# A change to a kernel

A Trainium2 kernel in raw Bass. Each change is traced through the code before it is run; then its result is given, and at the end why.

## The inputs

From the reference program:

~~~python
D_MODEL = 1024
BATCH = 1
SEQ = 256
DEPTH = 2
DEC_BATCH = 8
DEC_SEQ = 1
PAST_LEN = 2048
PAGE_SIZE = 128
D_A = D_MODEL // 2
H_A = 4
DK_A = D_A // H_A
DV_A = D_A // H_A
D_B = D_MODEL // 2
NB_B = 4
BS_B = D_B // NB_B
CONV_W = 4
RG_C = 8.0
H_C = 4
D_C = D_MODEL // 2
DK_C_TOT = D_MODEL // 4
DK_C = DK_C_TOT // H_C
DV_C = D_C // H_C
GATE_RANK = 16
GLA_TAU = 16.0
CHUNK = 64
FFN_DIM = 2816
N_SUB = 3
EPS = 1e-6
IN_SPLITS = (D_A, D_A, D_A, D_A, D_B, D_B, DK_C_TOT, DK_C_TOT, D_C, D_C, GATE_RANK, D_MODEL, D_MODEL, D_MODEL)
N_IN = sum(IN_SPLITS)
kernel_name = 'hybrid_hgrn2_rglru_gla_macaron_adaln_step'
_drawn_inputs = setup_inputs
def setup_inputs(seed: int = 0) -> dict:
    key = jax.random.key(seed)
    ks = iter(jax.random.split(key, 40))
    nrm = lambda shape, s: s * jax.random.normal(next(ks), shape, jnp.float32)
    a0 = jax.random.uniform(next(ks), (DEPTH, D_B), jnp.float32, minval=0.9, maxval=0.999)
    return {
        'x_prompt': nrm((BATCH, SEQ, D_MODEL), 1.0),
        'x_sample': nrm((DEC_BATCH, DEC_SEQ, D_MODEL), 1.0),
        'c_prompt': nrm((BATCH, D_MODEL), 1.0),
        'c_sample': nrm((DEC_BATCH, D_MODEL), 1.0),
        'state_hgrn': nrm((DEPTH, DEC_BATCH, H_A, DK_A, DV_A), 1.0),
        'state_conv': nrm((DEPTH, DEC_BATCH, CONV_W - 1, D_B), 1.0),
        'state_rglru': nrm((DEPTH, DEC_BATCH, D_B), 0.5),
        'state_gla': nrm((DEPTH, DEC_BATCH, H_C, DK_C, DV_C), 1.0),
        'w_ada': nrm((DEPTH, D_MODEL, N_SUB * 3 * D_MODEL), D_MODEL ** -0.5),
        'b_ada': nrm((DEPTH, N_SUB * 3 * D_MODEL), 0.02),
        'norm_gain': 1.0 + nrm((DEPTH, N_SUB, D_MODEL), 0.02),
        'w_ffn_in': nrm((DEPTH, 2, D_MODEL, 2 * FFN_DIM), D_MODEL ** -0.5),
        'w_ffn_out': nrm((DEPTH, 2, FFN_DIM, D_MODEL), FFN_DIM ** -0.5),
        'w_in': nrm((DEPTH, D_MODEL, N_IN), D_MODEL ** -0.5),
        'hgrn_lb_logits': nrm((DEPTH, D_A), 0.1),
        'hgrn_norm': 1.0 + nrm((DEPTH, DV_A), 0.02),
        'conv_w': nrm((DEPTH, CONV_W, D_B), CONV_W ** -0.5),
        'conv_b': nrm((DEPTH, D_B), 0.02),
        'rg_wa': nrm((DEPTH, NB_B, BS_B, BS_B), BS_B ** -0.5),
        'rg_ba': nrm((DEPTH, D_B), 0.02),
        'rg_wx': nrm((DEPTH, NB_B, BS_B, BS_B), BS_B ** -0.5),
        'rg_bx': nrm((DEPTH, D_B), 0.02),
        'rg_lambda': jnp.log(a0) - jnp.log1p(-a0),
        'gla_w_alpha': nrm((DEPTH, GATE_RANK, DK_C_TOT), GATE_RANK ** -0.5),
        'gla_b_alpha': nrm((DEPTH, DK_C_TOT), 0.02),
        'gla_norm': 1.0 + nrm((DEPTH, DV_C), 0.02),
        'w_br_a': nrm((DEPTH, D_A, D_MODEL), D_A ** -0.5),
        'w_br_b': nrm((DEPTH, D_B, D_MODEL), D_B ** -0.5),
        'w_br_c': nrm((DEPTH, D_C, D_MODEL), D_C ** -0.5),
        'w_out': nrm((DEPTH, D_MODEL, D_MODEL), D_MODEL ** -0.5),
        'final_norm': 1.0 + nrm((D_MODEL,), 0.02),
    }
def setup_inputs(seed=0):
    import zlib
    import numpy as np
    out = dict(_drawn_inputs(seed))
    spreads = {}
    factors = {'hgrn_norm': 4.955,
     'conv_b': 2.745,
     'rg_ba': 8.0,
     'rg_bx': 7.784,
     'gla_b_alpha': 4.283,
     'gla_norm': 5.151,
     'final_norm': 2.765}
    for name, (base, spread) in spreads.items():
        noise = np.random.default_rng([zlib.crc32(name.encode()), seed]).standard_normal(out[name].shape)
        drawn = base * np.exp(spread * noise) if base else spread * noise
        out[name] = __import__('jax').numpy.asarray(drawn.astype(out[name].dtype))
    for name, factor in factors.items():
        out[name] = (out[name] * factor).astype(out[name].dtype)
    return out
~~~

## The kernel

This version passes the check below. Parts that the changes do not touch are left out, as marked.

~~~python
import concourse.bass as bass
from concourse import mybir
from contextlib import ExitStack
F = mybir.dt.float32
FR = mybir.dt.float32r
I32 = mybir.dt.int32
ACT = mybir.ActivationFunctionType
ALU = mybir.AluOpType
P = 128
D = 1024
KT = D // P
T, NB = 256, 8
NT = T + NB
NL = 2
FFN = 2816
FT = FFN // P
H = 4
EPS = 1e-6
SLOTS, RAW, LOOK, UC = 4, 6, 3, 1024
WARM = 4
FIRST = 16
FIRST_GROUPS = (range(0, 8), range(8, 11), range(11, 13), range(13, 16))
FIRST_OF = {n: i for i, g in enumerate(FIRST_GROUPS) for n in g}
UW = NT + 10
HY, HM = 8, 8
U_IN, U_OUT, U_MIX = 2 * FT, 3 * KT, 82
OUT_K = (8, 8, 6)
BASE = {}
# ... lines 29 to 32 left out
UNITS = _at
def unit_at(l, stage, k):
    return l * UNITS + BASE[stage] + k
MIX_ADA = (10, 16, 29, 44, 53, 71)
ADA_BLOCKS = [(0, 1), (0, 0)]
ADA_FIRST = {}
def plan_ada():
    for l in range(NL):
        for stage, places, blocks in (
                ("in0", (11, 20, 29, 38), [(l, 2), (l, 3)]),
                ("out0", (3, 11), [(l, 4)]),
                ("mix", MIX_ADA, [(l, 5), (l, 6), (l, 7)]),
                ("in1", (11, 20, 29, 38), [(l, 8), (l + 1, 0)]),
                ("out1", (3, 11), [(l + 1, 1)])):
            blocks = [b for b in blocks if b[0] < NL]
            for n, place in enumerate(places[:2 * len(blocks)]):
                ADA_FIRST[(l, stage, place)] = 8 * len(ADA_BLOCKS) + 4 * n
            ADA_BLOCKS.extend(blocks)
plan_ada()
def ada_done(l, stage, place):
    n = ADA_FIRST.get((l, stage, place))
    return None if n is None or n % 8 == 0 else n // 8
def load_order():
    groups = {unit_at(l, stage, place) + LOOK: n for (l, stage, place), n in ADA_FIRST.items()}
    out = []
    for n in range(NL * UNITS):
        out.append(("m", n))
        if n in groups:
            out += [("a", groups[n] + i) for i in range(4)]
    return out
LOADS = load_order()
LOAD_AT = {load: c for c, load in enumerate(LOADS)}
AT = {'ca': 9, 'alpha': 11, 'A_vT': 14, 'A_sT': 16, 'C_sT': 30, 'C_vT': (32, 34), 'A_out': 50, 'C_out': 56, 'A_kT': 59, 'A_S': 63, 'C_kT': 68, 'C_S': 70, 'tailT': 73, 'kv': (23, 25, 36, 41, 44, 48), 'so': (24, 28, 38, 44, 47, 52), 'st': (14, 17, 33, 37, 44, 48)}
EARLY_AT = {'A_abs': 7, 'A_ln': 9, 'A_ls': 9, 'A_exp': 10, 'A_k': 11, 'A_f': 10, 'C_z': 10, 'C_ln': 15, 'C_ls': 16, 'C_f': 19, 'conv': (9, 10, 14, 15), 'conv_hi': 18, 'conv_lo': 19, 'A_qs': 15, 'C_qs': 17}
HEAD_AT = {'A': {'sq': 51, 'ms': 52, 'root': 54, 'inverse': 54, 'spread': (55, 56), 'scaled': (56, 58), 'high': 59, 'low': 59}, 'C': {'sq': 57, 'ms': 59, 'root': 62, 'inverse': 62, 'spread': (64, 67), 'scaled': (64, 67), 'high': 67, 'low': 67}}
C_AQ, C_AF, C_AI, C_AG, C_BX, C_BG = 0, 512, 1024, 1536, 2048, 2560
C_CQ, C_CK, C_CV, C_CG, C_CA, C_MA, C_MB, C_MC = 3072, 3328, 3584, 4096, 4608, 4624, 5648, 6672
# ... lines 70 to 88 left out
MIX = mixer_units()
assert len(MIX) == U_MIX
COLS = dict(f=C_AF, q=C_AQ, i=C_AI, cq=C_CQ, ck=C_CK, cv=C_CV, bx=C_BX, bg=C_BG, cg=C_CG, ag=C_AG,
            ma=C_MA, mb=C_MB, mc=C_MC)
BY_ACT = {"bg", "wa", "wx", "ma", "mb", "mc", "i", "cq", "ck", "cv"}
def mixer_groups():
    out = []
    for u, (kind, what, j) in enumerate(MIX):
        e = "A" if what in BY_ACT else "V"
        if kind in ("in", "out"):
            out.append((e, what, j, u))
        elif kind == "rg":
            out += [(e, what, n, u) for n in range(4)]
        elif kind == "br":
            out += [(e, "br" + what, 2 * j + n, u) for n in range(2)]
        out += [("V", "so", i, u) for i in (4, 5) if AT["so"][i] == u]
    return out
MG = mixer_groups()
GI = {(what, j): n for n, (_, what, j, _) in enumerate(MG)}
def early(l, f):
    return HY if (l, f) != (0, 0) else 0
EV, G_BASE = "", {}
# ... lines 111 to 120 left out
def ev_count(e, g):
    return EV[:g].count(e)
def last_on_bank(b):
    return max(n for n in range(len(MG)) if n % 3 == b)
U_GROUPS = (range(0, 4), range(4, 7), range(7, 8))
U_END = {g[-1]: i for i, g in enumerate(U_GROUPS)}
U_LAST = {t: g[-1] for g in U_GROUPS for t in g}
def u_tile_at(b, t):
    return b * (KT + 3) + t + sum(e < t for e in U_END)
def u_group_at(b, i):
    return u_tile_at(b, U_GROUPS[i][-1]) + 1
U_AT = {13: 0, 14: 1, 15: 2, 16: 3, 17: 4, 18: 5, 20: 6}
SCRATCH = 4096
PC = dict(gain=0, convw=24, convb=40, rba=44, rbx=48, lam=52, glab=56, hnorm=58, gnorm=59, lb=60,
          fnorm=68, bada=76, low=148, oml=152, nsp=156, nsp2=160)
NPAR = 164
LEVELS = [0, 1, 2, 4, 8, 16, 32, 64, 128]
PE_LV = {'A': (17, 20, 24, 28, 31, 33, 38, 43, 45), 'C': (24, 30, 34, 37, 41, 43, 47, 50, 54)}
RG_AT = {'tanh': 22, 'gate': 25, 'exp': 26, 'square': 28, 'scaled': 30, 'root': 29, 'u': 32, 'scan': 32, 'y': 35, 'high': 37, 'low': 37}
BATCHES = [("A", 0), ("A", 1), ("A", 2), ("A", 3), ("C", 0), ("C", 1)]
def trunk(nc, x_prompt, x_sample, c_prompt, c_sample, state_hgrn, state_conv, state_rglru, state_gla,
# ... lines 142 to 145 left out
    with ctx:
        def sem(name):
            return ctx.enter_context(nc.semaphore(name))
        def sb(name, shape, dt=F, c=ctx):
            return c.enter_context(nc.sbuf_tensor(name, shape, dt))
# ... lines 151 to 162 left out
        ident = sb("ident", [P, P])
        ones = sb("ones", [P, T])
        mask = sb("mask", [P, 8, P])
        rstd = sb("rstd", [P, 1, UW])
# ... lines 167 to 174 left out
        VTA = sb("VTA", [P, 2, 512])
# ... lines 176 to 195 left out
        XB = sb("XB", [P, 8, NT], c=c2)
        X = {"A": sb("xA", [P, 2, 4, NT], c=c2), "C": sb("xC", [P, 2, 2, NT], c=c2)}
        V = {"A": sb("vA", [P, 4, NT], c=c2), "C": sb("vC", [P, 4, NT], c=c2)}
        GT = {"A": sb("gA", [P, 4, NT], c=c2), "C": sb("gC", [P, 4, NT], c=c2)}
# ... lines 200 to 214 left out
        B, Q, K = {"A": bA, "C": bC}, {"A": qA, "C": qC}, {"A": kA, "C": kC}
        YH = {"a": yH[:, 0:4], "b": yH[:, 4:8], "c": zH[:, 0:4]}
        YL = {"a": yL[:, 0:4], "b": yL[:, 4:8], "c": zL[:, 0:4]}
        flat = lambda t_: t_[:, :, :].rearrange("p k t -> p (k t)")
        O = {"A": Q["A"], "C": V["C"]}
        VT = {"A": VTA, "C": flat(V["A"])[:, 0:D].rearrange("p (t n) -> p t n", t=2)}
        KTT = {"A": flat(K["A"])[:, 0:D].rearrange("p (t n) -> p t n", t=2),
# ... lines 222 to 226 left out
        DEC = {"A": X["A"][:, 1, :, 0:T], "C": X["C"][:, 1, :, 0:T]}
        crow, hrow = X["A"][0:24, 0, 0:2].rearrange("p k t -> p (k t)"), X["A"][0:NB, 1, 0:2].rearrange("p k t -> p (k t)")
        gate_c = [sg[:, 0], sg[:, 1], X["A"][:, 1, 2], X["A"][:, 1, 3], XB[:, 0], XB[:, 1], XB[:, 2], XB[:, 3]]
        BK = [ctx.enter_context(nc.psum_tensor(f"bank{i}", [P, 512], F)) for i in range(8)]
        AUX = BK[4:]
        vd = nc.dram_tensor("v_rows", [NL, 2, H, NB, P], F).ap()
# ... lines 233 to 238 left out
        PER = {}
        S = {}
        def event(name, per=1):
            S[name], PER[name] = sem(name), per
# ... lines 243 to 277 left out
        set_load = [sem(f"set_load{i}") for i in range(3)]
        set_pool, set_pe, set_dve, set_act = (sem(n) for n in ("set_pool", "set_pe", "set_dve", "set_act"))
        fin_dve, fin_act, fin_pe, y_out = (sem(n) for n in ("fin_dve", "fin_act", "fin_pe", "y_out"))
        def wait(eng, name, L, i=0):
            eng.wait_ge(S[name], L * PER[name] + i + 1)
        def bc(ap, shape):
            return ap.broadcast_to(shape)
        def unit(L, stage, k):
            return L * UNITS + BASE[stage] + k
        def raw_of(kind, n):
            return LOAD_AT[(kind, n)] % RAW
        def has_landed(eng, kind, n):
            c = LOAD_AT[(kind, n)]
            eng.wait_ge(landed[c % RAW], (c // RAW + 1) * 16)
        def load(sp, kind, n, dst, src):
            c = LOAD_AT[(kind, n)]
            if c >= RAW:
                was, m = LOADS[c - RAW]
                if was == "m":
                    sp.wait_ge(lo_done, m + 1 + SLOTS)
                else:
                    sp.wait_ge(S["ada_used"], m + 1)
            sp.dma_start(dst, src).then_inc(landed[c % RAW], 16)
        def cols_of(n):
            n %= UNITS
            for stage in ("out0", "out1"):
                if BASE[stage] <= n < BASE[stage] + U_OUT:
                    return OUT_K[(n - BASE[stage]) % 3] * P
            if BASE["mix"] <= n < BASE["mix"] + U_MIX:
                return 512 if MIX[n - BASE["mix"]][0] == "rg" else UC
            return UC
        def split_hi(act, n):
            if n >= NL * UNITS:
                return
            s, r, w = n % SLOTS, raw_of("m", n), cols_of(n)
            has_landed(act, "m", n)
            act.wait_ge(unit_done, n + 1)
            nc.scalar.activation(whi[:, s, 0:w], raw[:, r, 0:w], ACT.Copy).then_inc(hi_done, 1)
        def split_lo(dve, n):
            if n >= NL * UNITS:
                return
            s, r, w = n % SLOTS, raw_of("m", n), cols_of(n)
            dve.wait_ge(hi_done, n + 1)
            nc.vector.tensor_tensor(wlo[:, s, 0:w], raw[:, r, 0:w], whi[:, s, 0:w].bitcast(F),
                                    ALU.subtract).then_inc(lo_done, 1)
        def unit_ready(pe, n):
            pe.wait_ge(lo_done, n + 1 + SLOTS)
        def unit_used(eng, n):
            eng.wait_ge(unit_done, n + 1 + SLOTS)
        def group_done(eng, L, stage, g):
            g += G_BASE[(L, stage)]
            e = EV[g]
            eng.wait_ge(evac[e], ev_count(e, g + 1))
        def u_of(L, sub):
            return (L, sub - 1) if sub else (L - 1, 2)
        def early_of(L, f):
            return 2 * L + f - 1
        def early_tile(k):
            return (sil, hid)[k % 2][:, k // 2 % 2]
        def in_bank(f, k):
            return BK[(k + 3 * f) % 4]
        def mm3(out, s, col, rh, rl, start, stop):
            a, b = whi[:, s, col:col + P], wlo[:, s, col:col + P]
            nc.tensor.matmul(out, a, rh, start=start, stop=False)
            nc.tensor.matmul(out, a, rl, start=False, stop=False)
            return nc.tensor.matmul(out, b, rh, start=False, stop=stop)
        def st_in_count(i):
            return 16 * (i // 2 + 1 + (1 if i >= 4 else 0))
        def evacuated(eng, L, what, j):
            group_done(eng, L, "mix", GI[(what, j)])
        def in_mix(b):
            return ADA_BLOCKS[b][1] in (5, 6, 7)
        def ada_bank(b):
            return BK[3] if in_mix(b) else AUX[b % 2]
        ADA_BEFORE = [max((p_ for p_ in range(b) if in_mix(p_) == in_mix(b) and (in_mix(b) or p_ % 2 == b % 2)),
# ... lines 353 to 368 left out
        N_ROWS = sum(len(r) for r in row_src) + NL
        block = ctx.enter_context(nc.Block())
        @block.sync
        def _(sp):
            r3 = lambda ap, k: ap.rearrange("p (k n) -> p k n", k=k)
            def ada_load(n):
                l, k = ADA_BLOCKS[n // 8]
                kt = n % 8
                src = w_ada[l, kt * P:(kt + 1) * P, k * D:(k + 1) * D]
                if n < FIRST:
                    sp.dma_start(first[:, n], src).then_inc(first_in[FIRST_OF[n]], 16)
                else:
                    load(sp, "a", n, raw[:, raw_of("a", n)], src)
            def in_load(L, f, k):
                n = unit(L, f"in{f}", k)
                col = k // 2 * P + (k % 2) * FFN
                load(sp, "m", n, r3(raw[:, raw_of("m", n)], KT),
                     w_ffn_in[L, f, :, col:col + P].rearrange("(k p) n -> p k n", p=P))
            def out_load(L, f, k):
                n = unit(L, f"out{f}", k)
                t, part = k // 3, k % 3
                src = w_ffn_out[L, f, part * 8 * P:(part * 8 + OUT_K[part]) * P, t * P:(t + 1) * P]
                load(sp, "m", n, r3(raw[:, raw_of("m", n), 0:OUT_K[part] * P], OUT_K[part]),
                     src.rearrange("(k p) n -> p k n", p=P))
# ... lines 393 to 402 left out
                    return
                elif kind == "br":
                    w = {"a": w_br_a, "b": w_br_b, "c": w_br_c}[what]
                    dst, src = r3(raw[:, s], 4), w[L, :, j * 256:(j + 1) * 256]
                else:
                    dst, src = r3(raw[:, s], KT), w_out[L, :, j * P:(j + 1) * P]
                load(sp, "m", n, dst, src.rearrange("(k p) n -> p k n", p=P))
            for n in range(13):
                ada_load(n)
            in_load(0, 0, 0)
            for n in range(13, FIRST):
                ada_load(n)
            for kind, n in LOADS[1:]:
                if kind == "a":
                    ada_load(n)
                    continue
                L, k = n // UNITS, n % UNITS
                if k < BASE["out0"]:
                    in_load(L, 0, k)
                elif k < BASE["mix"]:
                    out_load(L, 0, k - BASE["out0"])
                elif k < BASE["in1"]:
                    mix_load(L, k - BASE["mix"])
                elif k < BASE["out1"]:
                    in_load(L, 1, k - BASE["in1"])
                else:
                    out_load(L, 1, k - BASE["out1"])
            for t in range(2):
                for half in range(2):
                    if half:
                        sp.wait_ge(fin_dve, 3 + t)
                    else:
                        sp.wait_ge(fin_act, KT + 4 + t)
                    sp.dma_start(y_p[0, t * P:(t + 1) * P, half * 512:half * 512 + 512],
                                 stage[:, t, half * 512:half * 512 + 512]).then_inc(y_out, 16)
            sp.wait_ge(fin_act, KT + 6)
            sp.wait_ge(fin_dve, 5)
            sp.dma_start(y_s[:, 0, :], xc[0:NB, 0, :]).then_inc(y_out, 16)
        @block.tensor
        def _(pe):
            mm, tr = nc.tensor.matmul, nc.tensor.transpose
            pe.sem_inc(unit_done, SLOTS)
            pe.wait_ge(set_pool, 2)
            pe.wait_ge(set_load[2], 48)
            for k in range(KT):
                last = tr(AUX[2][:, k * 9:k * 9 + 9], xc[0:9, 1, k * P:(k + 1) * P], ident[0:9, 0:9])
            last.then_inc(set_pe, 1)
            pe.wait_ge(set_load[1], 32)
            for t in range(2):
                for k in range(KT):
                    last = tr(BK[2 * t + k // 4][:, (k % 4) * P:(k % 4 + 1) * P],
                              stage[:, t, k * P:(k + 1) * P], ident[:, :])
            last.then_inc(set_pe, 1)
            for k in range(KT):
                last = tr(AUX[3][:, k * 8:k * 8 + 8], xc[0:8, 0, k * P:(k + 1) * P], ident[0:8, 0:8])
            last.then_inc(set_pe, 1)
            pe.wait_ge(set_dve, 1)
            def ada_units(n0, count):
                for n in range(n0, n0 + count):
                    b, kt = n // 8, n % 8
                    ps = ada_bank(b)
                    if kt == 0 and ADA_BEFORE[b] is not None:
                        wait(pe, "ada_turned", 0, ADA_BEFORE[b])
                    if n < FIRST:
                        pe.wait_ge(first_in[FIRST_OF[n]], 16 * len(FIRST_GROUPS[FIRST_OF[n]]))
                        tile = first[:, n, :]
                    else:
                        has_landed(pe, "a", n)
                        tile = raw[:, raw_of("a", n), :]
                    src = tile.rearrange("p (b j i) -> p j b i", j=4, i=32)
                    for j in range(4):
                        last = mm(ps[32 * j:32 * j + 32, 0:256].rearrange("p (b i) -> p b i", i=32),
                                  cst[:, kt], src[:, j], start=(kt == 0), stop=(kt == KT - 1))
                    last.then_inc(S["ada_used"], 1)
            def ada_group(L, stage, k):
                n = ADA_FIRST.get((L, stage, k))
                if n is not None:
                    ada_units(n, 4)
            def add_squares(L, sub, k):
                wait(pe, "sq_ready", L, sub * KT + k)
                for j in range(4):
                    last = mm(AUX[3][32 * j:32 * j + 32, 0:NT // 4], ones[:, 0:32],
                              tmp[:, k, NT // 4 * j:NT // 4 * (j + 1)], start=(k == 0), stop=(k == KT - 1))
                if k == KT - 1:
                    last.then_inc(S["ms_done"], 1)
            def add_final_squares(k):
                wait(pe, "sq_ready", NL, k)
                last = mm(AUX[3][:, 0:NT], ones[:, 0:P], tmp[:, k], start=(k == 0), stop=(k == KT - 2))
                if k == KT - 2:
                    last.then_inc(S["ms_done"], 1)
            def spread_root(L, sub):
                wait(pe, "rec_q", L, sub)
                for j in range(4):
                    last = mm(AUX[3][:, 128 + NT // 4 * j:128 + NT // 4 * (j + 1)], bc(ident[:, 32 * j:32 * j + 1], [P, P]),
                              rq[:, :], start=True, stop=True)
                last.then_inc(S["spread_q"], 1)
            def keep_warm(n):
                for _ in range(n):
                    mm(AUX[2][:, 0:T], ones[:, 0:P], ones[:, :], start=True, stop=True)
            def ffn(L, f):
                si, so = f"in{f}", f"out{f}"
# ... lines 504 to 507 left out
                for k in range(U_IN):
# ... lines 509 to 517 left out
                    for kt in range(KT):
                        if k < first:
# ... lines 520 to 527 left out
                            if k == 1 and kt == 4:
                                spread_root(L, 2 * f)
                            continue
                        if (L, f, k) == (0, 0, 0):
                            pe.wait_ge(set_dve, 2 + KT + 1 + kt + 1)
# ... lines 533 to 559 left out
            def final_T(k):
                pe.wait_ge(fin_act, k + 1)
                for t in range(2):
                    bank = AUX[k // 4] if t == 0 else (AUX[2], BK[3])[k // 4]
                    last = tr(bank[:, (k % 4) * P:(k % 4 + 1) * P], uf[:, k, t * P:(t + 1) * P], ident[:, :])
                return last
            def final_samples(k):
                return tr(BK[k // 4][0:NB, (k % 4) * P:(k % 4 + 1) * P], uf[:, k, T:NT], ident[:, :])
            def ca_sums(L):
                pe.wait_ge(alpha_in, (L + 1) * 80)
                for j in range(4):
                    for kt in (2 * j, 2 * j + 1):
                        last = mm(AUX[3][32 * j:32 * j + 32, 0:NT], wca[:, kt, :], tmp[:, kt], start=(kt % 2 == 0),
                                  stop=(kt % 2 == 1))
                last.then_inc(S["ca_mm"], 1)
            def alpha(L):
                wait(pe, "ca_done", L)
                pe.wait_ge(set_pool, 4)
                for jj in range(2):
                    last = mm(AUX[2][:, jj * 256:jj * 256 + 256], wal[:, jj * P:(jj + 1) * P],
                              ca[:, 0:256], start=True, stop=True)
                for jj in range(2):
                    last = mm(AUX[3][:, jj * 8:jj * 8 + 8], wal[:, jj * P:(jj + 1) * P],
                              ca[:, 256:264], start=True, stop=True)
                last.then_inc(S["C_alpha"], 1)
            def level(L, br, li):
                m = LEVELS[li]
                if li:
                    wait(pe, br + "_up", L, li - 1)
                    wait(pe, br + "_sc", L, li - 1)
                elif br == "A":
                    wait(pe, "A_k", L)
                    evacuated(pe, L, "q", 3)
                    wait(pe, "A_vTe", L)
                else:
                    wait(pe, "C_f", L)
                    evacuated(pe, L, "ck", 1)
                    wait(pe, "C_z", L)
                for tile in range(2):
                    if m == 128 and tile == 1:
                        continue
                    for h in range(H):
                        rows_ = slice(0, P) if br == "A" else slice(64 * (h % 2), 64 * (h % 2) + 64)
                        j = h if br == "A" else h // 2
                        s0 = tile * P
                        t0 = P if m == 128 else tile * P
                        k_, q_ = K[br][rows_, j, s0:s0 + P], Q[br][rows_, j, t0:t0 + P]
                        n = P if m in (0, 128) else 64
                        if br == "A":
                            bank, col = (tile, h * P) if m == 0 else (0, tile * 256 + h * n)
                        else:
                            bank, col = 2 + h % 2, (h // 2 * 2 + tile) * n if m < 128 else h // 2 * n
                        out = AUX[bank][:, col:col + n]
                        if m in (32, 64):
                            for c in range(0, P, 2 * m):
                                last = mm(AUX[bank][c:c + m, col:col + m], K[br][rows_, j, s0 + c:s0 + c + m],
                                          Q[br][rows_, j, s0 + c + m:s0 + c + 2 * m], start=True, stop=True)
                            continue
                        if 0 < m < P:
                            out = out.rearrange("p (n m) -> p n m", m=m)
                            q_ = q_.rearrange("p (n two m) -> p n two m", two=2, m=m)[:, :, 1]
                        last = mm(out, k_, q_, start=True, stop=True)
                last.then_inc(S[br + "_mm"], 1)
            def values_T(L, br, t, bank):
                for h in range(H):
                    last = tr(AUX[bank][:, h * P:(h + 1) * P], V[br][:, h, t * P:(t + 1) * P], ident[:, :])
                return last
            def outputs(L, br):
                wait(pe, br + "_sc", L, 8)
                if br == "A":
                    wait(pe, "A_vTe", L)
                    wait(pe, "soe", L, 4)
                else:
                    wait(pe, "C_vTe", L, 1)
                base = 0 if br == "A" else 2
                for h in range(H):
                    o = AUX[base + h // 2][:, (h % 2) * T:(h % 2 + 1) * T]
                    v0, v1 = (VT[br][:, t, h * P:(h + 1) * P] for t in range(2))
                    mm(o, v0, sc[br][:, h, 0:T], start=True, stop=False)
                    last = mm(o[:, P:T], v1, sc[br][:, h, T:T + P], start=False, stop=True)
                last.then_inc(S[br + "_o"], 1)
            def kend_T(L, br):
                wait(pe, br + "_up", L, 8)
                wait(pe, br + "_y", L, 1)
                base = 0 if br == "A" else 2
                for t in range(2):
                    for h in range(4 if br == "A" else 2):
                        last = tr(AUX[base + t][:, h * P:(h + 1) * P], K[br][:, h, t * P:(t + 1) * P], ident[:, :])
                last.then_inc(S[br + "_kT"], 1)
            def final_state(L, br):
                wait(pe, br + "_kTe", L)
                dk = P if br == "A" else 64
                base = 0 if br == "A" else 2
                for h in range(H):
                    for t in range(2):
                        last = mm(AUX[base][0:dk, h * P:(h + 1) * P], KTT[br][:, t, h * dk:(h + 1) * dk],
                                  VT[br][:, t, h * P:(h + 1) * P], start=(t == 0), stop=(t == 1))
                last.then_inc(S[br + "_S"], 1)
            def sample_o(L, i, bank):
                br, j = BATCHES[i]
                wait(pe, "st_new", L, i)
                if i == 0:
                    wait(pe, "A_sc", L, 0)
                    wait(pe, "A_qs", L)
# ... lines 664 to 671 left out
                for e in range(1 if br == "A" else 2):
                    rows_ = slice(0, P) if br == "A" else slice(64 * e, 64 * e + 64)
                    q_ = qs[rows_, j if br == "A" else 4 + j]
                    for n in range(4):
                        last = mm((AUX[1], bank)[e][32 * n:32 * n + 32, 0:256].rearrange("p (b v) -> p b v", b=NB), q_,
                                  st[rows_, i % 2, :, 32 * n:32 * n + 32], start=True, stop=True)
                last.then_inc(S["so"], 1)
            def head_ms(L, br):
                wait(pe, br + "_sq", L)
                base = 0 if br == "A" else 2
                for h in range(H):
                    last = mm(AUX[base][32 * h:32 * h + 32, 0:NT], ones[:, 0:32], X["A"][:, 0, h], start=True, stop=True)
                last.then_inc(S[br + "_ms"], 1)
            def head_spread(L, br, pair):
                base = 0 if br == "A" else 2
                if pair == 0:
                    wait(pe, br + "_rec", L)
                    wait(pe, "soe", L, 5)
                else:
                    wait(pe, br + "_y", L, 0)
                for e in range(2):
                    r_ = 32 * (2 * pair + e)
                    last = mm(AUX[base + e][:, 0:NT], bc(ident[r_:r_ + 32, r_:r_ + 1], [32, P]),
                              X["A"][r_:r_ + 32, 1, 0], start=True, stop=True)
                last.then_inc(S[br + "_spread"], 1)
            def mixer(L):
                g = [0]
                def take_bank():
                    if g[0] < 3:
                        group_done(pe, L, "out0", 4 + g[0])
                    if g[0] >= 3:
                        group_done(pe, L, "mix", g[0] - 3)
                    g[0] += 1
                    return BK[(g[0] - 1) % 3]
                for u, (kind, what, j) in enumerate(MIX):
# ... lines 707 to 709 left out
                    if kind == "in":
                        ps = take_bank()
                        for k in range(KT):
                            if u < HM:
# ... lines 714 to 718 left out
                                if u == 1 and k == 4:
                                    spread_root(L, 1)
                                continue
                            if u == HM and k % 2 == 0:
                                wait(pe, "h_lo", L, 4 + k // 2)
                            last = mm3(ps[:, 0:NT], s, k * P, hH[:, k], hL[:, k], k == 0, k == KT - 1)
                    elif kind == "rg":
                        wait(pe, "conv_lo", L)
                        for n in range(4):
                            last = mm3(take_bank()[:, 0:NT], s, n * P, zH[:, n], zL[:, n], True, True)
                            if n < 3:
                                last.then_inc(S["rg_mm"], 1)
# ... lines 731 to 736 left out
                    elif j == 0:
                        two = [take_bank()[:, 0:NT] for _ in range(2)]
                        for i, ks_ in ((0, range(6)), (1, range(6)), (0, (6, 7))):
                            if i:
                                unit_ready(pe, n + 1)
                            for k in ks_:
                                if k < 6:
                                    wait(pe, "m_low", L, k)
                                else:
                                    wait(pe, "m_lo", L, k - 6)
                                last = mm3(two[i], (n + i) % SLOTS, k * P, yH[:, k], yL[:, k], k == 0, k == KT - 1)
                    else:
                        ps = two[1] if j == 1 else take_bank()[:, 0:NT]
                        for k in range(6 if j == 1 else 0, KT):
                            last = mm3(ps, s, k * P, yH[:, k], yL[:, k], k == 0, k == KT - 1)
# ... lines 752 to 805 left out
            ada_units(0, 6)
            pe.wait_ge(set_pool, 3)
            for k in range(KT):
                add_squares(0, 0, k)
# ... lines 810 to 829 left out
            pe.wait_ge(fin_act, KT)
            for out, c in ((BK[2][:, 0:1], slice(0, P)), (BK[2][:, 1:2], slice(P, T)), (BK[2][0:NB, 2:3], slice(T, NT))):
                mm(out, rstd[:, 0, c], ident[:, 0:1], start=True, stop=False)
                last = mm(out, tmp[:, KT - 1, c], ones[:, 0:1], start=False, stop=True)
            last.then_inc(fin_pe, 1)
            pe.wait_ge(fin_act, KT + 1)
# ... lines 836 to 838 left out
        def _(pool):
            g = nc.gpsimd
            g.memset(ident[:, :], 0.0).then_inc(set_pool, 1)
            pool.wait_ge(set_pool, 1)
            g.affine_select(out=ident[:, :], in_=ident[:, :], compare_op=ALU.not_equal, fill=1.0, base=0,
                            pattern=[[-1, P]], channel_multiplier=1).then_inc(set_pool, 1)
            g.memset(cst[:, :, :], 0.0)
            g.memset(ones[:, :], 1.0)
            g.memset(epst[:, :], EPS)
            g.memset(rstd[:, :, NT:UW], 1.0)
# ... lines 849 to 851 left out
            g.iota(mask[:, 1, :].bitcast(I32), pattern=[[0, P]], base=0, channel_multiplier=1)\
             .then_inc(set_pool, 1)
            pool.wait_ge(set_pool, 3)
            g.memset(qs[:, :, :], 0.0)
            g.memset(wal[:, :], 0.0).then_inc(set_pool, 1)
            n_mask = [1]
            def pm_(ins):
                ins.then_inc(set_mask, 1)
                n_mask[0] += 1
                pool.wait_ge(set_mask, n_mask[0])
# ... lines 862 to 868 left out
            def st_load(L, i):
                br, j = BATCHES[i]
                if i >= 2:
                    wait(pool, "so", L, i - 2)
                    pool.wait_ge(st_out[i % 2], L * 48 + (i // 2) * 16)
                if br == "A":
                    src = state_hgrn[L:L + 1, :, j].rearrange("o b d v -> d (o b) v")
                    g.dma_start(st[:, i % 2], src).then_inc(st_in[i % 2], 16)
                else:
                    src = state_gla[L:L + 1, :, 2 * j:2 * j + 2].rearrange("o b e d v -> e d (o b) v")
                    for e in range(2):
                        g.dma_start(st[64 * e:64 * e + 64, i % 2], src[e]).then_inc(st_in[i % 2], 16)
            def st_store(L, i):
                br, j = BATCHES[i]
                wait(pool, "st_new", L, i)
                if br == "A":
                    dst = hg_s[L:L + 1, :, j].rearrange("o b d v -> d (o b) v")
                else:
                    dst = gl_s[L:L + 1, :, 2 * j:2 * j + 2].rearrange("o b e d v -> (e d) (o b) v")
                g.dma_start(dst, st[:, i % 2]).then_inc(st_out[i % 2], 16)
            def rows_out(L, n):
                wait(pool, "v_rows", L, n)
                for q in range(4):
                    g.dma_start(vd[L, n, :, :, 32 * q:32 * q + 32].rearrange("h b i -> b h i"),
                                vr["AC"[n]][32 * q + 24:32 * q + 32, :].rearrange("b (h i) -> b h i", h=H)).then_inc(vd_out, 16)
            def outer(L, i):
# ... lines 895 to 899 left out
                pool.wait_ge(vd_out, L * 128 + (64 if br == "A" else 128))
                parts = [(slice(0, P), j)] if br == "A" else [(slice(64 * e, 64 * e + 64), 2 * j + e) for e in range(2)]
                for rows_, h in parts:
                    n = rows_.stop - rows_.start
# ... lines 904 to 909 left out
                if br == "C" and j == 0:
                    evacuated(pool, L, "ck", 1)
                k_ = K[br][:, j, T:NT].rearrange("p (b o) -> p b o", o=1)
                v_ = vb.rearrange("p (b v) -> p b v", b=NB)
                g.tensor_tensor(v_, v_, bc(k_, [P, NB, P]), ALU.mult).then_inc(S["kv"], 1)
            def mixer(L):
                lx = slice(L, L + 1)
                if L:
                    wait(pool, "ca_mm", L - 1)
                    wait(pool, "C_alpha", L - 1)
                else:
                    pool.wait_ge(set_pool, 4)
                    unit_used(pool, unit(0, "in0", 8))
                g.dma_start(wca[:, :, :], w_in[L, :, C_CA:C_CA + 32].rearrange("(k p) n -> p k n", p=P)).then_inc(alpha_in, 16)
# ... lines 924 to 970 left out
        def _(act):
            def a(out, in_, func, **k):
                return nc.scalar.activation(out, in_, func, **k)
# ... lines 974 to 978 left out
            for l in range(NL):
                for row, src in row_src[l]:
                    act.dma_start(rows[row:row + src.shape[0], l, :], src).then_inc(set_load[0], 16)
                act.dma_start(rows[0:72, 2 + l, :], b_ada[l].rearrange("(t p) -> t p", p=P)).then_inc(set_load[0], 16)
            act.wait_ge(set_pool, 3)
            a(scrap[:, :], epst[:, :], ACT.Sqrt)
            for k in range(KT):
# ... lines 986 to 988 left out
            def small_act():
                act.wait_ge(set_dve, 2 + KT + 1 + KT + 1)
                a(setup_t[:, 0:2, 0:4], setup_t[:, 0:2, 0:4], ACT.Exp).then_inc(set_act, 1)
                a(setup_t[:, 4:6, 0:4], setup_t[:, 4:6, 0:4], ACT.Exp).then_inc(set_act, 1)
                act.wait_ge(set_act, KT + 3)
                a(setup_t[:, 4:6, 0:4], setup_t[:, 4:6, 0:4], ACT.Ln, bias=1.0).then_inc(set_act, 1)
                nc.scalar.preload_act_table_set("silu_and_others")
            seq = [0]
            def A_(ins):
                ins.then_inc(act_seq, 1)
                seq[0] += 1
            def own(L):
                act.wait_ge(act_seq, seq[0])
            def square(L, i):
                wait(act, "x_ready", L, i)
                a(tmp[:, i % KT], x[:, i % KT], ACT.Square).then_inc(S["sq_ready"], 1)
            def load_sqrt(L):
                a(scrap[:, :], epst[:, :], ACT.Sqrt)
            def root(L, sub):
                wait(act, "ms_done", L, sub)
                a(rq[:, :], AUX[3][:, 0:NT // 4], ACT.Sqrt, bias=epst[:, 0:1], scale=1.0 / D).then_inc(S["root_q"], 1)
            def root_copy(L, sub):
                wait(act, "spread_q", L, sub)
                a(rstd[:, 0, 0:NT], AUX[3][:, 128:128 + NT], ACT.Copy).then_inc(S["root_done"], 1)
            def norm_pair(L, sub, p_):
                if p_ == 0:
                    wait(act, "G_ready", L, sub)
                wait(act, "xn_ready", L, sub * 4 + p_)
                for k in range(2 * p_, 2 * p_ + 2):
                    last = a(tmp[:, k, 0:T], tmp[:, k, 0:T], ACT.Identity, scale=Gs[:, k, 0:1],
                             bias=mod[:, sub * 24 + k, 0:1])
                last.then_inc(S["h_p"], 1)
            def high(L, sub, p_):
                wait(act, "h_p", L, sub * 4 + p_)
                if p_ == 0:
                    wait(act, "h_s", L, sub)
                a(hH[:, 2 * p_:2 * p_ + 2], tmp[:, 2 * p_:2 * p_ + 2], ACT.Copy).then_inc(S["h_hi"], 1)
            def apply_norm(L, sub):
                for p_ in range(4):
                    norm_pair(L, sub, p_)
                    if p_ >= 1:
                        high(L, sub, p_ - 1)
                high(L, sub, 3)
            def shift_high(l, sub):
                wait(act, "mod_ready", 0, ADA_BLOCKS.index((l, 3 * sub)))
                a(uH[:, :, UW - 1:UW], mod[:, sub * 24:sub * 24 + 8, 0:1], ACT.Copy)
                a(uH[:, :, NT:UW - 1], mod[:, sub * 24:sub * 24 + 8, :], ACT.Copy).then_inc(S["shift_hi"], 1)
            def u_high(L, b, t):
                if t == 0:
                    l, sub = (L, b + 1) if b < 2 else (L + 1, 0)
                    wait(act, "G_ready", l, sub)
                wait(act, "x_ready", L, (b + 1) * KT + t)
                a(uH[:, t, 0:T], x[:, t, 0:T], ACT.Copy, scale=Gs[:, t, 0:1]).then_inc(S["u_hi"], 1)
                if t in U_END:
                    i = U_END[t]
                    g = slice(U_GROUPS[i][0], t + 1)
                    wait(act, "u_s", L, b * 3 + i)
                    a(uH[:, g, T:NT], us[:, g], ACT.Copy).then_inc(S["u_hi"], 1)
            def ffn(L, f):
# ... lines 1048 to 1054 left out
                for k in range(U_IN):
                    n, pair = unit(L, si, k), k // 2
                    if k < first:
                        split_hi(act, n + LOOK)
                        if k == 0:
                            root(L, sub)
                            continue
                        if k == 1:
                            root_copy(L, sub)
# ... lines 1064 to 1090 left out
                for k in range(U_OUT):
# ... lines 1092 to 1096 left out
                    if final:
                        continue
                    if k == 13:
                        shift_high(l, sub)
# ... lines 1101 to 1110 left out
            def final_scaled(k):
                c = PC["fnorm"] + k
                a(uf[:, k], x[:, k], ACT.Copy, scale=par_all[:, 0, c:c + 1]).then_inc(fin_act, 1)
            def mixer(L):
                z, x0, x1, kk = B["A"], X["A"][:, 0], X["A"][:, 1], K["A"]
                EVAC = {
# ... lines 1117 to 1124 left out
                for u, (kind, what, j) in enumerate(MIX):
# ... lines 1126 to 1141 left out
                    for n, (e, w, t, ug) in enumerate(MG):
                        if ug != u or e != "A":
                            continue
                        if w in ("wa", "wx"):
                            wait(act, "conv_lo", L)
# ... lines 1147 to 1243 left out
                    O_SCALE = {"A": 0.5, "C": 1.0}
# ... lines 1245 to 1316 left out
            act.wait_ge(fin_dve, 1)
            for t, bank in enumerate((AUX[0], AUX[2])):
                a(stage[:, t, 0:512], bank[:, :], ACT.Copy, scale=rc[:, t:t + 1]).then_inc(fin_act, 1)
            act.wait_ge(fin_dve, 2)
            a(xc[0:NB, 0, 0:512], BK[0][0:NB, :], ACT.Copy, scale=rc[0:NB, 2:3]).then_inc(fin_act, 1)
            act.wait_ge(y_out, 80)
        @block.vector
        def _(dve):
# ... lines 1325 to 1327 left out
            def neg_abs(out, in_):
                return v.scalar_tensor_tensor(out, in_, -1.0, in_, ALU.mult, ALU.min)
            dve.sem_inc(lo_done, SLOTS)
            seq = [0]
            def V_(ins):
                ins.then_inc(dve_seq, 1)
                seq[0] += 1
            def own(L):
                dve.wait_ge(dve_seq, seq[0])
            def st_(ins):
                V_(ins)
                own(0)
            dve.wait_ge(set_pe, 1)
            dve.wait_ge(set_pool, 3)
            st_(v.tensor_copy(cst[:, :, 0:9], AUX[2][:, 0:72].rearrange("p (k c) -> p k c", k=KT)))
            dve.sem_inc(set_dve, 1)
# ... lines 1344 to 1355 left out
            def small_start():
                for c in (slice(PC["rba"], PC["rbx"] + 4), slice(PC["hnorm"], PC["gnorm"] + 1)):
                    st_(v.tensor_single_scalar(par_all[:, :, c], par_all[:, :, c], 0.5, ALU.mult))
                st_(tt(s4(2), logits[:, 0], logits[:, 1], ALU.max))
                st_(tt(s8(0), logits, bc(setup_t[:, 2:3, 0:4], [P, NL, 4]), ALU.subtract))
                st_(neg_abs(s8(4), both("lam")))
                dve.sem_inc(set_dve, 1)
# ... lines 1363 to 1382 left out
            def to_mod(b):
                wait(dve, "ada_used", 0, 8 * b + 7)
                if b:
                    wait(dve, "mod_ready", 0, b - 1)
                v.transpose(adaT[:, :], ada_bank(b)[:, 0:256]).then_inc(S["ada_turned"], 1)
                wait(dve, "ada_turned", 0, b)
                l, k = ADA_BLOCKS[b]
                c0_ = PC["bada"] + 8 * k
                tt(mod[:, 8 * k:8 * k + 8], adaT[:, :].rearrange("p (t r) -> p t r", r=32)[:, :, 0:9],
                   bc(par_all[:, l, c0_:c0_ + 8].rearrange("p (t o) -> p t o", o=1), [P, 8, 9]), ALU.add)\
                    .then_inc(S["mod_ready"], 1)
            def ada_ends(L, stage, place):
                b = ada_done(L, stage, place)
                if b is None:
                    return
                to_mod(b)
                l, k = ADA_BLOCKS[b]
                wait(dve, "mod_ready", 0, b)
                if k % 3 == 1:
                    gains(l, k // 3)
                if k % 3 == 2:
                    gates(l, k // 3)
            def gains(L, sub):
                gain = par_all[:, L, PC["gain"] + sub * 8:PC["gain"] + sub * 8 + 8].rearrange("p (k o) -> p k o", o=1)
                v.scalar_tensor_tensor(Gs[:, :, :], mod[:, sub * 24 + 8:sub * 24 + 16, :], 1.0,
                                       bc(gain, [P, KT, 9]), ALU.add, ALU.mult).then_inc(S["G_ready"], 1)
            def gates(L, sub):
                V_(v.tensor_single_scalar(gate[:, :, :], mod[:, sub * 24 + 16:sub * 24 + 24, :], 0.5, ALU.mult))
            def scale_samples(L, sub):
                own(L)
                wait(dve, "G_ready", L, sub)
                V_(tt(tmp[:, :, T:NT], tmp[:, :, T:NT], Gs[:, :, 1:9], ALU.mult))
                own(L)
                tt(tmp[:, :, T:NT], tmp[:, :, T:NT], mod[:, sub * 24:sub * 24 + 8, 1:9], ALU.add)\
                    .then_inc(S["h_s"], 1)
            def inverse_root(L, sub):
                wait(dve, "root_q", L, sub)
                v.reciprocal(rq[:, :], rq[:, :]).then_inc(S["rec_q"], 1)
            def normed_samples(L, sub):
                wait(dve, "root_done", L, sub)
                V_(tt(tmp[:, :, T:NT], x[:, :, T:NT], bc(rstd[:, :, T:NT], [P, KT, NB]), ALU.mult))
            def normed(L, sub, p_):
                k = slice(2 * p_, 2 * p_ + 2)
                tt(tmp[:, k, 0:T], x[:, k, 0:T], bc(rstd[:, :, 0:T], [P, 2, T]), ALU.mult)\
                    .then_inc(S["xn_ready"], 1)
            def low(L, sub, p_):
                k = slice(2 * p_, 2 * p_ + 2)
                wait(dve, "h_hi", L, sub * 4 + p_)
                tt(hL[:, k], tmp[:, k], hH[:, k].bitcast(F), ALU.subtract).then_inc(S["h_lo"], 1)
            def shift_low(L, b):
                sub = (b + 1) % 3
                wait(dve, "shift_hi", L, b)
                for c, n in ((UW - 1, 1), (NT, 9)):
                    tt(uL[:, :, c:c + n], mod[:, sub * 24:sub * 24 + 8, 0:n], uH[:, :, c:c + n].bitcast(F), ALU.subtract)
            def u_samples(L, t):
                if t not in U_END:
                    return
                g = slice(U_GROUPS[U_END[t]][0], t + 1)
                own(L)
                tt(us[:, g], x[:, g, T:NT], Gs[:, g, 1:9], ALU.mult).then_inc(S["u_s"], 1)
# ... lines 1443 to 1455 left out
            def take_early(ps, k, group):
                te = early_tile(k)
                tt(te, ps[:, 0:UW], rstd[:, 0, :], ALU.mult).then_inc(evac["V"], 1)
                group_done(dve, *group)
                return te
            def add_tile(L, ps, t):
                V_(tt(t8[:, t], ps[:, T:NT], gate[:, t, 1:9], ALU.mult))
                v.scalar_tensor_tensor(x[:, t, 0:T], ps[:, 0:T], gate[:, t, 0:1], x[:, t, 0:T], ALU.mult, ALU.add)\
                    .then_inc(evac["V"], 1)
                own(L)
                V_(tt(x[:, t, T:NT], x[:, t, T:NT], t8[:, t], ALU.add))
                own(L)
                dve.sem_inc(S["x_ready"], 1)
# ... lines 1469 to 1474 left out
                def low_hidden(pair):
                    wait(dve, "hid_hi", L, pair + f * FT)
                    tt(hidL[:, pair], hid[:, pair % 2, 0:NT], hidH[:, pair].bitcast(F), ALU.subtract)\
                        .then_inc(S["hid_lo"], 1)
# ... lines 1479 to 1539 left out
            def mixer(L):
# ... lines 1541 to 1544 left out
                def conv_tile(j):
                    wait(dve, "conv_base", L, j)
                    for d in range(1, 4):
                        own(L)
                        V_(v.scalar_tensor_tensor(cv[:, j, d:T], bx[:, j, 0:T - d], pcol("convw", (3 - d) * 4 + j), cv[:, j, d:T],
                                                  ALU.mult, ALU.add))
                def conv_samples():
                    taps = soT[:, 0:96].rearrange("p (j b i) -> p j b i", j=4, i=3)
                    w = par_all[:, L, PC["convw"]:PC["convw"] + 12].rearrange("p (i j o) -> p j o i", j=4, o=1)
                    V_(tt(taps, cbuf[:, :, 0:24].rearrange("p j (b i) -> p j b i", i=3), bc(w, [P, 4, NB, 3]), ALU.mult))
                    own(L)
                    for i in range(3):
                        V_(tt(cv[:, :, T:NT], cv[:, :, T:NT], taps[:, :, :, i], ALU.add))
                        own(L)
                def halves(t_, m):
                    return t_.rearrange("p h (n two m) -> p h n two m", two=2, m=m)
                def decay(br, m):
                    off = T - 2 * T // m
                    return B[br][:, :, 0:T] if m == 1 else DEC[br][:, :, off:off + T // m]
                def update(br, li):
# ... lines 1565 to 1567 left out
                    if li == 1:
                        if br == "A":
                            wait(dve, "A_f", L)
                        else:
                            wait(dve, "C_f", L)
                        tt(q_, q_, B[br][:, :, 0:T], ALU.mult).then_inc(S[br + "_up"], 1)
                        return
                    m = 2 ** (li - 2)
# ... lines 1576 to 1634 left out
                for u, (kind, what, j) in enumerate(MIX):
# ... lines 1636 to 1776 left out
                    if u == EARLY_AT["A_qs"]:
                        evacuated(dve, L, "q", 3)
                        dve.wait_ge(set_pool, 4)
                        v.tensor_copy(qs[:, 0:4, 0:NB], Q["A"][:, :, T:NT]).then_inc(S["A_qs"], 1)
                    if u == EARLY_AT["C_qs"]:
# ... lines 1782 to 1824 left out
                    for br in "AC":
# ... lines 1826 to 1834 left out
                        if u == at["inverse"]:
                            wait(dve, br + "_root", L)
                            v.reciprocal(r_, r_).then_inc(S[br + "_rec"], 1)
                        for pair in range(2):
                            if u == at["scaled"][pair]:
# ... lines 1840 to 1898 left out
            for t, bank in enumerate((AUX[1], BK[3])):
                v.tensor_scalar(stage[:, t, 512:1024], bank[:, :], rc[:, t:t + 1], None, ALU.mult).then_inc(fin_dve, 1)
            v.tensor_scalar(xc[0:NB, 0, 512:1024], BK[1][0:NB, :], rc[0:NB, 2:3], None, ALU.mult).then_inc(fin_dve, 1)
_INS = ['x_prompt', 'x_sample', 'c_prompt', 'c_sample', 'state_hgrn', 'state_conv', 'state_rglru', 'state_gla',
# ... lines 1903 to 1905 left out
_OUTS = [(1, T, D), (NB, 1, D), (NL, 1, 4, 128, 128), (NL, NB, 4, 128, 128), (NL, 1, 3, 512), (NL, NB, 3, 512),
         (NL, 1, 512), (NL, NB, 512), (NL, 1, 4, 64, 128), (NL, NB, 4, 64, 128)]
def kernel(**inputs):
# ... lines 1909 to 1913 left out
    for name in _INS:
        a = _np.ascontiguousarray(inputs[name])
        arrays[f"in_{name}"] = a
        args.append(nc.dram_tensor(f"in_{name}", a.shape, mybir.dt.from_np(a.dtype), kind="ExternalInput").ap())
    for i, shape in enumerate(_OUTS):
        args.append(nc.dram_tensor(f"out_{i}", shape, F, kind="ExternalOutput").ap())
# ... lines 1920 to 1923 left out
~~~

## The check

Each version is built for the chip and then run in the instruction-level simulator with its race detector on. The run must end, and the outputs must be finite and agree with the reference within bounds. A version can fail by a data race, a semaphore race, a deadlock, NaN or inf, wrong values, a read of memory that it has not written, or a refusal by the build. The simulator fills memory that was never written with NaN and refuses most reads of bytes that still belong to an earlier tile. The race detector takes semaphore waits and drains, with what follows from them, as order. Queue order serves between TensorE's matmuls and transposes, except in the row-tile case below; on another engine it does not order a compute instruction's write after an earlier compute instruction's read, whatever the distance. It also counts as data races, when nothing orders them, two engines on one PSUM bank and 32-partition quadrant, reads included; two matmuls from different row tiles of one tiling mode into one bank and quadrant; and two Pool instructions in which different Q7 cores both read or both write the same 16 partitions, the cores being counted from each operand's start partition. A wait on an engine's compute instruction covers its earlier compute instructions. Most reads of SBUF or PSUM bytes last written under another tensor's name are refused, padding included.

## Change 1, to the kernel above

~~~diff
--- before.py
+++ after.py
@@ -609,16 +609,22 @@
                             bank, col = (tile, h * P) if m == 0 else (0, tile * 256 + h * n)
                         else:
                             bank, col = 2 + h % 2, (h // 2 * 2 + tile) * n if m < 128 else h // 2 * n
-                        out = AUX[bank][:, col:col + n]
-                        if m in (32, 64):
+                        if m < 32:
+                            w = 16 if m else 32
+                            for c in range(4):
+                                r_ = slice(32 * c, 32 * c + 32)
+                                out, q_c = AUX[bank][r_, col + w * c:col + w * c + w], q_[:, r_]
+                                if m:
+                                    out = out.rearrange("p (n m) -> p n m", m=m)
+                                    q_c = q_c.rearrange("p (n two m) -> p n two m", two=2, m=m)[:, :, 1]
+                                last = mm(out, k_[:, r_], q_c, start=True, stop=True)
+                            continue
+                        if m < 128:
                             for c in range(0, P, 2 * m):
                                 last = mm(AUX[bank][c:c + m, col:col + m], K[br][rows_, j, s0 + c:s0 + c + m],
                                           Q[br][rows_, j, s0 + c + m:s0 + c + 2 * m], start=True, stop=True)
                             continue
-                        if 0 < m < P:
-                            out = out.rearrange("p (n m) -> p n m", m=m)
-                            q_ = q_.rearrange("p (n two m) -> p n two m", two=2, m=m)[:, :, 1]
-                        last = mm(out, k_, q_, start=True, stop=True)
+                        last = mm(AUX[bank][:, col:col + n], k_, q_, start=True, stop=True)
                 last.then_inc(S[br + "_mm"], 1)
             def values_T(L, br, t, bank):
                 for h in range(H):
~~~

### Trace

1. There is one hunk, inside `level(L, br, li)` on the tensor queue.
   - Levels with `m < 32`, that is m = 0, 1, 2, 4, 8, 16, replace one matmul per (tile, h) by four matmuls. Each uses 32 stationary columns and writes 32 partitions of `AUX[bank]`, at columns `col + w*c` of width `w` (32 for m = 0, 16 otherwise).
   - The block form for m = 32 and 64 is now guarded by `if m < 128`.
   - m = 128 keeps the full matmul with the slice written inline.
   - `last.then_inc(S[br + "_mm"], 1)` and every wait stay. No reader is altered.

2. Index check, m = 0. Here n = 128 and w = 32.
   - For br A, tile 0, h = 0, `bank, col` = (0, 0). c = 0 writes partitions 0:32, columns 0:32 from keys 0:32 and queries 0:32. c = 3 writes partitions 96:128, columns 96:128.
   - For h = 3, col = 384, and c = 3 ends at 512, the bank's end.
   - The old output at (key i, query t) sat at row i, column col + t. The new blocks sit at the same addresses, so the diagonal is in place.

3. Index check, 0 < m < 32. Here n = 64 and w = 16.
   - m = 1: `q_c` is 32 queries split as (16, 2, 1), giving 16 odd queries. The output is 16 columns at col + 16c. The old output put query pair p at column p, and pairs 16c..16c+15 are the queries 32c..32c+31, so the address agrees.
   - m = 4: 32 = 4·2·4, giving 4·4 = 16 columns, which agrees.
   - m = 16: 32 = 1·2·16, giving 16 columns.
   - A level pairs keys and queries inside a 2m window of at most 32. The needed entries therefore all lie in the written blocks.

4. m = 32, 64 and 128. m = 32 gives c = 0, 64 and m = 64 gives c = 0, both as before. m = 128 falls to the last line with n = 128 and `AUX[bank][:, col:col + n]`, the old expression. No name is left undefined, since `out` is assigned before use in the new branch.

5. Are the operands legal?
   - A stationary operand of 32 columns with output starts 0, 32, 64, 96 fits the column-tile starts in the Trainium skill's TensorE page. Start partition 96 with 32 rows is the same form that the printed `ada_units` uses on `ps[32 * j:32 * j + 32, ...]`.
   - For C, `rows_` starts at 0 or 64 with 64 rows, which are legal row positions.
   - `k_[:, r_]` and `q_[:, r_]` slice an access pattern's free dimension, and the patterns stay inside the 128 columns.
   - The element type is unchanged.

6. Do row tiles collide in one bank and quadrant? A uses all 128 rows. In C, h even uses rows 0:64 and bank 2, while h odd uses rows 64:128 and bank 3, by `2 + h % 2`. Two row tiles never meet in one bank. Column tiles of one bank write different quadrants, and queue order covers the rest.

7. Does `start=True` spoil another block? It clears the written-bits of bank × quadrant, not data. Each matmul is a single start-and-stop group and nothing accumulates afterwards, so earlier blocks keep their data.

8. Completion: `last` is now h = 3, c = 3 of the last tile. The skill states that matmuls start and complete in program order, so one increment on the last covers all. Counts per level stay at one.

9. What of the bytes that are no longer written? At m = 0 the old code wrote the complete 128 × 512 of each bank. The new code writes a quarter: for each h, four diagonal 32 × 32 blocks. The other three quarters keep whatever was there. The consumer is on the vector side, in the left-out `update`/`mixer` lines, and the diff does not touch it. It was written against a full product, and `mask = sb("mask", [P, 8, P])` indicates masking over whole tiles. Its exact operation is not printed.

10. Are the stale bytes finite for A at level 0, layer 0? The banks are `AUX[0]` and `AUX[1]`. `level` waits on `A_vTe` before writing, which suggests `values_T` used them, and that function writes h·128 for h = 0..3, all 512 columns. The `bank` argument is not printed. If it is these banks, the leftovers are finite values, and a zero mask turns them into zero.

11. The same for C, bank 2. `alpha` writes `AUX[2][:, jj * 256:jj * 256 + 256]` for jj = 0, 1, all 512 columns on 128 partitions. `level` waits on `C_z` after it. The leftovers are finite here.

12. The same for C, bank 3, that is `AUX[3]`. The printed writers before unit 24 of layer 0 are:
    - the setup transposes, columns 0:64;
    - `add_squares`, 0:66;
    - `spread_root`, 128 + 66j up to 392;
    - `ca_sums`, 0:264;
    - `alpha`, 0:16.

    None reaches columns 392:512. `C_vT` at (32, 34), `C_S` at 70 and `final_T` come later than `PE_LV['C'][0]` = 24. C level 0 with h = 3, tile 1 gives col = (1·2 + 1)·128 = 384, so its region is 384:512. The new code writes there only the blocks 384:416 on rows 0:32, 416:448 on rows 32:64, and so on. Row 0, column 450, for instance, was never written by any printed line. In the old code the full matmul wrote it.

13. What does the reader do with that? Scores need zeros where the key comes after the query, since `outputs` multiplies the whole `sc[br][:, h, 0:T]`. Producing them in one pass is a multiply of the bank by a diagonal mask, and NaN times zero is NaN. A predicated copy into a zeroed `sc` would not carry NaN. The printed lines do not decide between the two. The m = 32 and 64 levels already used blocks, so their reader must avoid the unwritten rows. No printed line shows the same care for the small levels.

14. Later levels reuse bytes already written. A at m ≥ 1 uses bank 0, columns tile·256 + h·64 up to 512. C at m ≥ 1 uses columns 0:256. The leftovers there are products of earlier levels or of the bank's earlier uses, finite unless level 0 already failed. In layer 1, `AUX[3]` has been filled by the layer 0 transposes and states.

15. Weighing: the addresses, tiles, bits and counts hold. The risk that remains is never-written PSUM in `AUX[3][:, 392:512]`, read whole by an unchanged consumer at C level 0 of layer 0. With a mask multiply the NaN enters `sc["C"]`, then `outputs`, then the branch result. A hidden earlier writer of those columns would save the version. The forecast is NaN, with moderate confidence.

Verdict before the run: it produces NaN or inf (chance of passing: 36 in 100).

### Result

The version read memory that it had not written, or went out of bounds.

~~~text
RuntimeError: Attempt to read data for psum tensor bank7 (id: 8) accessed memory that's partially uninitialized
~~~

## Trying a fix

Step 12 found it: bank7 is `AUX[3]`, the odd-head C bank, and at level 0 of layer 0 columns 392:512 outside the new diagonal blocks have no printed writer. One finite write there during setup, before anything reads the bank, supplies them and keeps all small blocks.

~~~diff
--- before.py
+++ after.py
@@ -454,4 +454,5 @@
                               stage[:, t, k * P:(k + 1) * P], ident[:, :])
             last.then_inc(set_pe, 1)
+            mm(AUX[3][:, 3 * P:4 * P], ident[0:8, :], ident[0:8, :], start=True, stop=True)
             for k in range(KT):
                 last = tr(AUX[3][:, k * 8:k * 8 + 8], xc[0:8, 0, k * P:(k + 1) * P], ident[0:8, 0:8])
~~~

The matmul writes zeros and ones to columns 384:512 on all partitions. `set_pool` at 2 already covers `ident`, no accumulation group is open, and the eight rows match the transposes that follow. `ca_sums` and `spread_root` fill columns 0:392 before unit 24. No count changes. The remaining risk is the unprinted reader: it likely masks finite leftovers to zero, but a narrower mask would now give wrong values. Chance of passing: 85 in 100.

The patched version passed the check.

The run confirms that finite data in `AUX[3]` columns 384:512 was all that was missing. Outside the new blocks the patch's own bytes are zeros, but other columns and layer 1 hold nonzero leftovers, so the right values show that the unprinted reader discards what lies there. It does not show whether that reader masks by a product, and it was not run on a chip. The patch cures the fault, keeps every block of the change and adds one setup matmul. Keeping the full product for C's h = 3, tile 1 at m = 0 would also do, but gives up a part of the change.

## Why change 1 failed

The rule, no read of never-written memory, is the checker's, as the message shows. Before the change the full `mm(out, k_, q_, ...)` of level 0 wrote each score tile whole ahead of its read.

On a chip the failing version stays open. By the Trainium skill's PSUM page, PSUM keeps what an earlier kernel left, so a NaN there would survive a multiply by zero but not a predicated copy.

The trace in hindsight. The cause forecast was right, the symptom not: the read itself is refused before any NaN is followed. Step 12 decided it.

Step 13 is false in "so their reader must avoid the unwritten rows": the earlier full products at level 0 had written those bytes, so no such care was needed.

Step 14 is false about the states in "filled by the layer 0 transposes and states": C's `final_state` writes `AUX[2]`. Of the transposes, `kend_T` reaches column 256 of `AUX[3]`, and the bank of C's `values_T` is not printed. `outputs` for h = 2, 3 fills all 512.

Steps 9, 10 and 13 rested on left-out lines. The results settle that no hidden writer filled the bank first, that the reader goes beyond the blocks, and, by the values of the patched version, that it discards what it finds there. Multiply or predicated copy stays open.

To carry over. When a full-tile matmul is cut to its diagonal blocks and the reader is unchanged, list every earlier writer of that PSUM bank by column and row, and check that those bytes no longer written which the reader still reads hold finite data, last written under the same tensor's name, before the first read, and that the reader discards them.
